# A change to a kernel

A Trainium2 kernel in raw Bass. Each change is traced through the code before it is run; then its result is given, and at the end why.

## The inputs

From the reference program:

~~~python
D_MODEL = 1024
BATCH = 1
SEQ = 256
DEPTH = 1
MEM_LEN = 256
MOBA_HEAD_DIM = 64
MOBA_HEADS = (D_MODEL // 2) // MOBA_HEAD_DIM
MOBA_WIDTH = MOBA_HEADS * MOBA_HEAD_DIM
MOBA_BLOCK = 256
MOBA_TOPK = 3
MOBA_Q_CHUNK = 16
GDN_HEAD_DIM = 128
GDN_HEADS = (D_MODEL // 2) // GDN_HEAD_DIM
GDN_WIDTH = GDN_HEADS * GDN_HEAD_DIM
GDN_CONV = 4
GDN_CHUNK = 64
MIX_WIDTH = MOBA_WIDTH + GDN_WIDTH
IN_SPLITS = [MOBA_WIDTH, MOBA_WIDTH, MOBA_WIDTH, 3 * GDN_WIDTH, GDN_WIDTH, GDN_HEADS, GDN_HEADS]
IN_PROJ_WIDTH = sum(IN_SPLITS)
XATTN_HEADS = 4
XATTN_HEAD_DIM = 128
XATTN_WIDTH = XATTN_HEADS * XATTN_HEAD_DIM
N_EXPERTS = 32
TOP_K = 4
D_FF_EXPERT = D_MODEL
SWIGLU_LIMIT = 7.0
SWIGLU_ALPHA = 1.702
MOE_BLOCK = 128
RMS_EPS = 1e-6
kernel_name = 'hybrid_moba_gdn_moe_block'
_drawn_inputs = setup_inputs
def setup_inputs(seed: int = 0) -> dict:
    key = jax.random.key(seed)
    ks = jax.random.split(key, 32)
    f32 = jnp.float32
    nrm = lambda k, shape, s: jax.random.normal(k, shape, f32) * s
    gain = lambda k, n: 1.0 + 0.01 * jax.random.normal(k, (DEPTH, n), f32)
    L = DEPTH
    dt = jnp.exp(jax.random.uniform(ks[6], (L, GDN_HEADS), f32, np.log(1e-3), np.log(1e-1)))
    return {
        'x': nrm(ks[0], (BATCH, SEQ, D_MODEL), 1.0),
        'mem': nrm(ks[1], (BATCH, MEM_LEN, D_MODEL), 1.0),
        'norm_mix_g': gain(ks[2], D_MODEL),
        'w_in': nrm(ks[3], (L, D_MODEL, IN_PROJ_WIDTH), D_MODEL ** -0.5),
        'gdn_conv_w': nrm(ks[4], (L, GDN_CONV, 3 * GDN_WIDTH), GDN_CONV ** -0.5),
        'gdn_A_log': jnp.log(jax.random.uniform(ks[5], (L, GDN_HEADS), f32, 1.0, 16.0)),
        'gdn_dt_bias': dt + jnp.log(-jnp.expm1(-dt)),
        'gdn_norm_g': gain(ks[7], GDN_HEAD_DIM),
        'moba_norm_g': gain(ks[8], MOBA_WIDTH),
        'w_out': nrm(ks[9], (L, MIX_WIDTH, D_MODEL), MIX_WIDTH ** -0.5),
        'norm_xattn_g': gain(ks[10], D_MODEL),
        'norm_mem_g': gain(ks[11], D_MODEL),
        'xattn_w_q': nrm(ks[12], (L, D_MODEL, XATTN_WIDTH), D_MODEL ** -0.5),
        'xattn_w_kv': nrm(ks[13], (L, D_MODEL, 2 * XATTN_WIDTH), D_MODEL ** -0.5),
        'xattn_w_o': nrm(ks[14], (L, XATTN_WIDTH, D_MODEL), XATTN_WIDTH ** -0.5),
        'norm_ffn_g': gain(ks[15], D_MODEL),
        'router_w': nrm(ks[16], (L, D_MODEL, N_EXPERTS), D_MODEL ** -0.5),
        'router_b': nrm(ks[17], (L, N_EXPERTS), 0.01),
        'w_gate_up': nrm(ks[18], (L, N_EXPERTS, D_MODEL, 2 * D_FF_EXPERT), D_MODEL ** -0.5),
        'b_gate_up': nrm(ks[19], (L, N_EXPERTS, 2 * D_FF_EXPERT), 0.01),
        'w_down': nrm(ks[20], (L, N_EXPERTS, D_FF_EXPERT, D_MODEL), D_FF_EXPERT ** -0.5),
        'b_down': nrm(ks[21], (L, N_EXPERTS, D_MODEL), 0.01),
        'final_norm_g': 1.0 + 0.01 * jax.random.normal(ks[22], (D_MODEL,), f32),
    }
def setup_inputs(seed=0):
    import zlib
    import numpy as np
    out = dict(_drawn_inputs(seed))
    spreads = {}
    factors = {'gdn_norm_g': 5.091,
     'moba_norm_g': 2.737,
     'norm_xattn_g': 8.0,
     'norm_mem_g': 8.0,
     'b_gate_up': 64.0,
     'b_down': 64.0,
     'final_norm_g': 180.434,
     'norm_ffn_g': 8.0,
     'router_b': 27.005}
    for name, (base, spread) in spreads.items():
        noise = np.random.default_rng([zlib.crc32(name.encode()), seed]).standard_normal(out[name].shape)
        drawn = base * np.exp(spread * noise) if base else spread * noise
        out[name] = __import__('jax').numpy.asarray(drawn.astype(out[name].dtype))
    for name, factor in factors.items():
        out[name] = (out[name] * factor).astype(out[name].dtype)
    return out
~~~

## The kernel

This version passes the check below. Parts that the changes do not touch are left out, as marked.

~~~python
from contextlib import ExitStack
import numpy as np
import concourse.bass as bass
from concourse import mybir
F32 = mybir.dt.float32
BF16 = mybir.dt.bfloat16
I32 = mybir.dt.int32
U32 = mybir.dt.uint32
ALU = mybir.AluOpType
ACT = mybir.ActivationFunctionType
AX = mybir.AxisListType
P = 128
HALF = 64
D_MODEL = 1024
SEQ = 256
TILES = SEQ // P
KB = D_MODEL // P
GH = 4
MH = 8
MHD = 64
CHUNK = 64
LEVELS = 6
E = 32
TOPK = 4
SLOTS = 64
PASSES = SEQ // SLOTS
PAIRS = E // 2
# ... lines 28 to 34 stand in the diff
GATHER_BANK, GATED_BANK, GATE_BANK, UP_BANK, ACT_T_BANK, Y_BANK = (0, 5), 6, (1, 3), (2, 4), (0, 5), 6
COMBINE_BANK = {1: 1, 0: 3}
ALPHA = 1.702
W_ORDER = ["gdn_k", "gdn_q", "gdn_v", "mem_k", "moba_v", "moba_q", "moba_k", "gdn_z", "mem_v",
           "out_a", "out_b", "x_q", "x_o"]
PRE = len(W_ORDER)
ROWS = {"mix": 0, "mem": 8, "xattn": 16, "ffn": 24, "moba": 32, "gdn": 36, "conv": 37}
N_ROWS = 37 + 4 * 12
# ... lines 43 to 49 stand in the diff
          "v2", "inter2", "gdn_z.2", "state2", "gdn_z.3", "probs_T1", "pv1", "score2", "v3", "inter3", "intra1",
          "mem_v.0", "probs_T2", "pv2", "score3", "mem_v.1", "probs_T3", "pv3", "mem_v.2",
          "gdn_oT", "moba_oT", "mem_v.3"]
LATE = ["mix_out0", "mix_out1", "x_hT0", "x_q0", "x_hT1", "x_q1", "x_score0", "x_score1", "x_probs_T0", "x_pv0",
        "x_out0", "x_probs_T1", "x_pv1", "x_out1", "f_T0", "logits0", "f_T1", "logits1", "slots", "count"]
def lay_out_jobs():
    jobs, chain = list(EARLY), 1
    for name in MIDDLE:
# ... lines 58 to 61 left out
        elif base.startswith(("score", "probs_T", "pv")):
# ... lines 63 to 66 left out
    jobs += [(name, (n + 2) % 4) for n, name in enumerate(LATE)]
# ... lines 68 to 73 left out
def bass_hybrid_block(nc, x, mem, norm_mix_g, w_in, gdn_conv_w, gdn_A_log, gdn_dt_bias, gdn_norm_g,
                      moba_norm_g, w_out, norm_xattn_g, norm_mem_g, xattn_w_q, xattn_w_kv, xattn_w_o,
                      norm_ffn_g, router_w, router_b, w_gate_up, b_gate_up, w_down, b_down, final_norm_g, out):
    with ExitStack() as ctx:
        sems = {}
        def S(name):
            if name not in sems:
                sems[name] = ctx.enter_context(nc.semaphore(name))
            return sems[name]
        ring = ctx.enter_context(nc.sbuf_tensor("ring", [P, RING * SLOT], F32))
        work = ctx.enter_context(nc.sbuf_tensor("work", [P, 27136], F32))
# ... lines 85 to 93 left out
        X, HT, M1, M2, M3, TOK, ZZ = 0, 2048, 4096, 8192, 10240, 13312, 16384
        QKT, MQ, MK, MV, OM, KM, VM, PP, PT = 17408, 18432, 20480, 21504, 22528, 23552, 24576, 25600, 26368
        x_sb = area(X, TILES, D_MODEL)
        hT = area(HT, KB, SEQ)
        oT = area(HT, KB, SEQ)
        mem_sb = area(M1, TILES, D_MODEL)
# ... lines 100 to 113 left out
        conv = area(M3, 12, SEQ)
# ... lines 115 to 122 left out
        rows = area(ZZ, P)
# ... lines 124 to 128 left out
        o_moba = area(OM, TILES, 512)
# ... lines 130 to 132 left out
        m_pT = area(PT, 2, 384)
# ... lines 134 to 147 left out
        y_sb = area(HT, 2, 512)
        g_T = area(HT + 1024, 2, SEQ)
# ... lines 150 to 161 left out
        ident = tiny(P)
        cols = tiny(N_ROWS)
# ... lines 164 to 166 left out
        w_ba = tiny(64).rearrange("p (a b) -> p a b", b=8)
        iota_s = tiny(SLOTS)
        before = tiny(P, BF16)
        ones = tiny(P, BF16)
        ss, rstd = tiny(TILES), tiny(TILES)
        mem_ss, mem_rstd = tiny(TILES), tiny(TILES)
        sum16, r16 = tiny(16), tiny(16)
        a_log, dt_bias = tiny(GH), tiny(GH)
# ... lines 175 to 180 left out
        table_out = tiny(1)
        count_max, count_i = tiny(1), tiny(1, I32)
        rt = [QKT]
        def routing(*dims):
            n = int(np.prod(dims))
            v = area(rt[0], *dims)
            rt[0] += n
            return v
        logits = routing(TILES, E)
        top8 = routing(TILES, 8)
        top_i = routing(TILES * 8).bitcast(U32).rearrange("p (a b) -> p a b", b=8)
        top_f = routing(TILES, 8)
        top_bias = routing(TILES)
        top_e = routing(TILES, 8)
# ... lines 195 to 204 stand in the diff
        choose = routing(SLOTS).bitcast(BF16).rearrange("p (a b) -> p a b", b=SLOTS)
        def idx_tiles():
            b = M2
            return (work[:, b:b + 128].bitcast(I32), work[:, b + 128:b + 129].bitcast(I32),
                    work[:, b + 256:b + 384].bitcast(I32), work[:, b + 384:b + 390].bitcast(I32),
                    work[:, b + 400:b + 406].bitcast(I32), area(b + 512, P), area(b + 640, 6), area(b + 650, 6))
        ps = ctx.enter_context(nc.psum_tensor("ps", [P, 4096], F32))
        def bank(b):
            return ps[:, 512 * b:512 * b + 512]
        def pair(name):
            p = JOBS[name][0]
            return ps[:, p * 1024:(p + 1) * 1024]
        def blocks(name):
            return pair(name).rearrange("p (b n) -> p b n", n=P)
        def halves(name):
            return pair(name).rearrange("p (b n) -> p b n", n=512)
# ... lines 221 to 224 left out
        def fill_done(ins, name):
            ins.then_inc(S(f"pair_filled{JOBS[name][0]}"), 1)
# ... lines 227 to 229 left out
        def drain_done(ins, name):
            ins.then_inc(S(f"pair_drained{JOBS[name][0]}"), 1)
        def drained(eng, name):
            p, use = JOBS[name]
            eng.wait_ge(S(f"pair_drained{p}"), use + 1)
        steps = {}
        def own(eng, ins, name):
            steps[name] = steps.get(name, 0) + 1
            ins.then_inc(S(name), 1)
            eng.wait_ge(S(name), steps[name])
# ... lines 240 to 249 left out
        def weights_used(ins, name):
            ins.then_inc(S(f"slot_free{W_ORDER.index(name) % RING}"), 1)
        FIRST_RING = PAIR_CHUNKS - len(extra)
        def chunk_place(c, first):
            if first and c in extra:
                return extra[c], f"extra_loaded{c}", None, 0
            if first:
# ... lines 257 to 260 left out
        row = lambda v: v.rearrange("a (b n) -> (a b) n", n=P)
        block = ctx.enter_context(nc.Block())
        @block.sync
        def _(sp):
            wi = w_in[0].rearrange("(k p) n -> p k n", p=P)
            kv = xattn_w_kv[0].rearrange("(k p) n -> p k n", p=P)
            wo = w_out[0].rearrange("(k p) n -> p k n", p=P)
            source = {"moba_q": wi[:, :, 0:512], "moba_k": wi[:, :, 512:1024], "moba_v": wi[:, :, 1024:1536],
                      "gdn_q": wi[:, :, 1536:2048], "gdn_k": wi[:, :, 2048:2560], "gdn_v": wi[:, :, 2560:3072],
                      "gdn_z": wi[:, :, 3072:3584], "mem_k": kv[:, :, 0:512], "mem_v": kv[:, :, 512:1024],
                      "out_a": wo[:, :, 0:512], "out_b": wo[:, :, 512:1024],
                      "x_q": xattn_w_q[0].rearrange("(k p) n -> p k n", p=P),
# ... lines 273 to 279 stand in the diff
                    sp.wait_ge(S(f"slot_free{s}"), n // RING)
# ... lines 281 to 286 stand in the diff
                for c in (0, 1, 2, 3, 6, 4, 7, 8, 5, 9, 10, 11) if first else range(PAIR_CHUNKS):
                    dst, loaded, free, use = chunk_place(c, first)
                    if c < 8:
                        src = gu[c // 4][:, 2 * (c % 4):2 * (c % 4) + 2, :]
                    else:
                        src = dn[(c - 8) // 2][:, 4 * (c % 2):4 * (c % 2) + 4, :]
                    if free:
                        sp.wait_ge(S(free), 2 * before + use)
                    else:
                        sp.wait_ge(S("biases_ready"), 1)
                        if c > min(extra):
                            drained(sp, "x_pv1")
                    sp.dma_start(dst.rearrange("p (k n) -> p k n", n=src.shape[2]), src).then_inc(S(loaded), 16)
            load_pair(0, 0, first=True)
            with sp.Fori(1, PAIRS) as i:
                load_pair(i, i)
            sp.wait_ge(S("count_ready"), 1)
            most = sp.value_load(count_i[0:1, 0:1], min_val=0, max_val=SEQ)
            with sp.If(most > SLOTS):
                with sp.Fori(1, PASSES) as r:
                    with sp.If(most > r * SLOTS):
                        with sp.Fori(0, PAIRS) as i:
                            load_pair(i, sp.snap(r * PAIRS + i))
            for t in range(TILES):
                sp.wait_ge(S("out_ready"), t + 1)
                sp.dma_start(out[0, t * P:(t + 1) * P, :], out_sb[:, t, :]).then_inc(S("out_stored"), 16)
            sp.wait_ge(S("out_stored"), 16 * TILES)
        @block.gpsimd
        def _(pool):
            p_row, p_col = idx_tiles()[0:2]
            own(pool, nc.gpsimd.memset(ident, 0.0), "pool_step")
            nc.gpsimd.affine_select(out=ident, in_=ident, compare_op=ALU.not_equal, fill=1.0, base=0,
                                    pattern=[[-1, P]], channel_multiplier=1).then_inc(S("ident_ready"), 1)
            nc.gpsimd.iota(p_row, pattern=[[1, P]], base=0, channel_multiplier=0)
            nc.gpsimd.iota(p_col, pattern=[[0, 1]], base=0, channel_multiplier=1).then_inc(S("indices_ready"), 1)
            own(pool, nc.gpsimd.memset(tri, 1.0), "pool_step")
            own(pool, nc.gpsimd.affine_select(out=tri, in_=tri, compare_op=ALU.is_ge, fill=0.0, base=0,
                                              pattern=[[1, P]], channel_multiplier=-1), "pool_step")
            nc.gpsimd.memset(tri[0:HALF, HALF:P], 0.0).then_inc(S("tri_ready"), 1)
            own(pool, nc.gpsimd.memset(causal, 0.0), "pool_step")
# ... lines 327 to 333 left out
            own(pool, nc.gpsimd.memset(before, 1.0), "pool_step")
            nc.gpsimd.affine_select(out=before, in_=before, compare_op=ALU.is_gt, fill=0.0, base=0,
# ... lines 336 to 338 left out
            nc.gpsimd.iota(iota_e, pattern=[[1, E]], base=0, channel_multiplier=0,
                           allow_small_or_imprecise_dtypes=True).then_inc(S("iota_e_ready"), 1)
            pool.wait_ge(S("iota_e_ready"), 1)
            for s in range(3):
                nc.gpsimd.iota(part_no[32 * s:32 * s + 32], pattern=[[0, 1]], base=0, channel_multiplier=1,
                               allow_small_or_imprecise_dtypes=True).then_inc(S("part_no_ready"), 1)
# ... lines 345 to 361 stand in the diff
            def root(v, after, count, name):
                act.wait_ge(S(after), count)
                nc.scalar.activation(v, v, ACT.Sqrt).then_inc(S(name), 1)
            def evacuate(name, dst, src):
                filled(act, name)
# ... lines 367 to 373 stand in the diff
            for t in range(TILES):
                root(by_tile(rstd, t), "x_mean", t + 1, "x_root")
            act.wait_ge(S("ab_loaded"), 32)
            nc.scalar.activation(a_log, a_log, ACT.Exp).then_inc(S("rate_ready"), 1)
            for t in range(TILES):
                act.wait_ge(S(f"mem_loaded{t}"), 16)
                squares(mem_sb, tok[:, 8 * t:8 * t + 8, :].rearrange("p a b -> p (a b)"), mem_ss, t, "mem_squared")
            root(mem_rstd, "mem_mean", 1, "mem_root")
            def silu_conv(n, name):
                drained(act, name)
                c = conv[:, 4 * n:4 * n + 4, :]
                nc.scalar.activation(c, c, ACT.Silu).then_inc(S("conv_silu"), 1)
            silu_conv(0, "gdn_k")
            filled(act, "gdn_ba")
            ba = pair("gdn_ba").rearrange("p (t n) -> p t n", n=512)
# ... lines 389 to 395 left out
            silu_conv(1, "gdn_q")
# ... lines 397 to 400 left out
            evacuate("k_T", k_T, blocks("k_T"))
            evacuate("q_T", q_T, blocks("q_T"))
            act.wait_ge(S("decay_args"), 1)
            nc.scalar.activation(decay, decay, ACT.Exp, scale=-1.0).then_inc(S("decay_ready"), 1)
# ... lines 405 to 412 stand in the diff
                for h in range(2):
                    n = 2 * (2 * hp + h)
                    nc.scalar.activation(m_p[:, h, 0:P], m_p[:, h, 0:P], ACT.Exp, bias=m_bias[:, 2 * h:2 * h + 1],
# ... lines 416 to 420 left out
            for name in MIDDLE:
# ... lines 422 to 424 left out
                elif name.startswith("probs_T"):
                    filled(act, name)
                    drain_done(nc.scalar.copy(m_pT, halves(name)[:, :, 0:384]), name)
                elif name.startswith("swap") and name != "swap0":
                    evacuate(name, swap, blocks(name))
                elif name == "moba_v.3":
                    evacuate(base, mv_sb, halves(base))
                elif name == "moba_q.3":
# ... lines 433 to 435 left out
                    q4 = pair(base).rearrange("p (b n) -> p b n", n=SEQ)
                    nc.scalar.copy(mq4[0:HALF, :, 0, :], q4[0:HALF])
                    drain_done(nc.scalar.copy(mq4[HALF:P, :, 1, :], q4[HALF:P]), base)
                elif name == "moba_k.3":
                    evacuate(base, mk_T, pair(base).rearrange("p (b n) -> p b n", n=SEQ))
                elif name == "gdn_z.3":
                    filled(act, base)
                    drain_done(nc.scalar.activation(z_sb, blocks(base), ACT.Silu), base)
                elif name == "u":
                    evacuate("u", u_sb, blocks("u"))
                elif name == "w_T":
                    evacuate("w_T", w_T, blocks("w_T"))
                elif name == "intra0":
                    evacuate("intra0", o_gdn[:, 0:4, :], blocks("intra0")[:, 0:4, :])
# ... lines 450 to 455 stand in the diff
            drained(act, "moba_oT")
            for s in range(3):
                act.dma_start(bias_raw[32 * s:32 * s + E, 0:2048], b_gate_up[0]).then_inc(S("bias_loaded"), 16)
                act.dma_start(bias_raw[32 * s:32 * s + E, 2048:3072], b_down[0]).then_inc(S("bias_loaded"), 16)
            act.dma_start(router_sb, router_w[0].rearrange("(k p) n -> p k n", p=P)).then_inc(S("router_loaded"), 16)
            act.dma_start(router_bias, router_b[0].partition_broadcast(P)).then_inc(S("router_loaded"), 16)
            act.wait_ge(S("bias_loaded"), 96)
            nc.scalar.copy(bias_hi[0:96, :], bias_raw[0:96, :]).then_inc(S("bias_high"), 1)
            for t in range(TILES):
                drained(act, f"mix_out{t}")
                squares(x_sb, xn[:, t, :], ss, t, "x1_squared")
# ... lines 467 to 474 left out
            load_table(ACT.Exp)
# ... lines 476 to 510 left out
            def expert(n, b):
# ... lines 512 to 514 left out
                nc.scalar.copy(act_T, bank(b).rearrange("p (b n) -> p b n", n=P)).then_inc(S("act_T_ready"), 1)
# ... lines 516 to 526 left out
            act.dma_start(final_gain, final_norm_g.partition_broadcast(P)).then_inc(S("final_gain_loaded"), 16)
# ... lines 528 to 534 left out
        def _(v):
            def step(ins):
                own(v, ins, "dve_step")
            v.wait_ge(S("indices_ready"), 1)
            p_row, p_col, j_sh, i_sh, i_bit, j_f, i_f, b_f = idx_tiles()
            for l in range(LEVELS):
                nc.vector.tensor_single_scalar(i_sh[:, l:l + 1], p_col, l, ALU.logical_shift_right) \
                    .then_inc(S("dve_step"), 1)
            steps["dve_step"] = LEVELS
            v.wait_ge(S("dve_step"), LEVELS)
# ... lines 545 to 552 left out
            def mean(acc, dst, n, after, count, name):
                v.wait_ge(S(after), count)
                nc.vector.tensor_scalar(dst, acc, 1.0 / n, EPS, ALU.mult, ALU.add).then_inc(S(name), 1)
# ... lines 556 to 574 left out
            drain_done(nc.vector.tensor_copy(cols, pair("const_cols")[:, 0:N_ROWS]), "const_cols")
# ... lines 576 to 585 left out
            def convolve(n, name):
                filled(v, name)
                src = pair(name).rearrange("p (b n) -> p b n", n=SEQ)
                for j in (3, 2, 1, 0):
                    back = 3 - j
                    for b in range(4):
# ... lines 592 to 595 left out
                        if j == 3:
                            ins = nc.vector.tensor_scalar(dst, src[:, b, :], w, None, ALU.mult)
                        else:
                            ins = nc.vector.scalar_tensor_tensor(dst, src[:, b, 0:SEQ - back], w, dst,
# ... lines 600 to 602 left out
                        elif b == 3:
                            drain_done(ins, name)
# ... lines 605 to 607 left out
            v.wait_ge(S("ab_loaded"), 32)
# ... lines 609 to 611 left out
            drain_done(nc.vector.tensor_tensor(t8(sp_v), ba[:, :, GH:2 * GH], over_t(dt_bias), ALU.add), "gdn_ba")
# ... lines 613 to 615 left out
            nc.vector.tensor_scalar(sp_e, sp_e, 1.0, None, ALU.add).then_inc(S("softplus_sum"), 1)
# ... lines 617 to 627 left out
            drain_done(nc.vector.tensor_copy(g_cum, pair("cum_g")[:, 0:8]), "cum_g")
# ... lines 629 to 642 left out
            nc.vector.tensor_scalar(r16, sum16, EPS, None, ALU.add).then_inc(S("l2_sums"), 1)
# ... lines 644 to 673 left out
            v.wait_ge(S("ident_ready"), 1)
# ... lines 675 to 685 left out
            def next_state(n):
                if n:
# ... lines 688 to 691 left out
                    drain_done(nc.vector.tensor_tensor(state, state, blocks(f"state{n}")[:, 0:4, :], ALU.add),
# ... lines 693 to 708 left out
            def moba_scores(name, n):
# ... lines 710 to 714 left out
                for h in range(2):
                    ins = nc.vector.tensor_tensor(p3[:, h], s3[:, h], causal, ALU.add)
                drain_done(ins, name)
# ... lines 718 to 723 left out
            def moba_outputs(name, n):
# ... lines 725 to 727 left out
                for t in range(TILES):
                    dst = o_moba[:, t, P * n:P * n + P].rearrange("p (h d) -> p h d", d=MHD)
                    src = halves(name)[:, t, 0:P].rearrange("p (h d) -> p h d", d=MHD)
                    ins = nc.vector.tensor_tensor(dst, src, spread(m_inv[:, 4 * n + t:4 * n + 4:2], MHD), ALU.mult)
                drain_done(ins, name)
            for name in MIDDLE[:MIDDLE.index("gdn_oT")]:
# ... lines 734 to 744 left out
                elif name.startswith("solve_T"):
# ... lines 746 to 748 left out
                elif name.startswith("solve"):
# ... lines 750 to 752 left out
                elif name.startswith("score"):
                    moba_scores(name, n)
                elif name.startswith("pv"):
                    moba_outputs(name, n)
                elif name.startswith("v"):
                    new_values(n)
                elif name.startswith("inter"):
                    inter(n)
                elif name.startswith("state"):
                    next_state(n)
                elif name == "intra0":
                    drained(v, name)
                    add_inter(1)
                elif name == "intra1":
# ... lines 767 to 787 stand in the diff
            filled(v, "gdn_oT")
            drain_done(nc.vector.tensor_scalar(oT[:, 4:8, :], pair("gdn_oT").rearrange("p (b n) -> p b n", n=SEQ),
                                               cols[:, ROWS["gdn"]:ROWS["gdn"] + 1], None, ALU.mult), "gdn_oT")
            filled(v, "moba_oT")
            drain_done(nc.vector.tensor_tensor(oT[:, 0:4, :], pair("moba_oT").rearrange("p (b n) -> p b n", n=SEQ),
                                               spread(cols[:, ROWS["moba"]:ROWS["moba"] + 4], SEQ), ALU.mult),
# ... lines 794 to 797 left out
            def residual(name, t):
                filled(v, name)
                drain_done(nc.vector.tensor_tensor(x_sb[:, t, :], x_sb[:, t, :], pair(name), ALU.add), name)
                drained(v, name)
            for t in range(TILES):
# ... lines 803 to 805 left out
                gained_T(f"x_hT{t}", hT, t, "xattn")
# ... lines 807 to 840 left out
            def choose_experts(t):
                name = f"logits{t}"
                filled(v, name)
                drain_done(nc.vector.tensor_tensor(logits[:, t, :], pair(name)[:, 0:E], router_bias, ALU.add), name)
                drained(v, name)
                step(nc.vector.max(top8[:, t, :], logits[:, t, :]))
                nc.vector.tensor_scalar(top_bias[:, t:t + 1], top8[:, t, 0:1], -1.0, None, ALU.mult) \
                    .then_inc(S("top_bias_ready"), 1)
                step(nc.vector.max_index(top_i[:, t, :], top8[:, t, :], logits[:, t, :]))
                step(nc.vector.tensor_copy(top_f[:, t, :], top_i[:, t, :]))
                for j in range(TOPK):
                    ins = nc.vector.tensor_scalar(hit[:, TOPK * t + j, :], iota_e, top_f[:, t, j:j + 1], None,
                                                  ALU.is_equal)
                step(ins)
                step(nc.vector.tensor_reduce(chosen[:, t, :], hit[:, TOPK * t:TOPK * t + TOPK, :].rearrange(
                    "p j e -> p e j"), AX.X, ALU.add))
                nc.vector.tensor_copy(chosen_b[:, t, :], chosen[:, t, :]).then_inc(S("chosen_ready"), 1)
# ... lines 858 to 860 left out
            gained_T("f_T0", hT, 0, "ffn")
# ... lines 862 to 866 left out
            v.wait_ge(S("iota_e_ready"), 1)
            choose_experts(0)
            gained_T("f_T1", hT, 1, "ffn")
            split_low(0)
# ... lines 871 to 897 stand in the diff
                drain_done(nc.vector.tensor_reduce(count_max, pair("count")[:, 0:E], AX.X, ALU.max), "count")
                drained(v, "count")
                nc.vector.tensor_copy(count_i, count_max).then_inc(S("count_ready"), 1)
                v.wait_ge(S("count_ready"), 1)
                return v.value_load(count_i[0:1, 0:1], min_val=0, max_val=SEQ)
            v.wait_ge(S("part_no_ready"), 3)
            v.wait_ge(S("iota_ready"), 1)
            def pick_pair(i):
                for k in range(2):
                    for t in range(TILES):
                        ins = nc.vector.tensor_scalar(pick[k][:, t, :], iota_s, slot_m[:, t, bass.ds(2 * i + k, 1)],
                                                      None, ALU.is_equal)
                ins.then_inc(S("picked"), 1)
            def pick_gated_pair(i):
                for t in range(TILES):
                    for q, k in enumerate((0, 1, 0)):
                        ins = nc.vector.tensor_scalar(
                            pick_gated[:, t, SLOTS * q:SLOTS * q + SLOTS], iota_s,
                            slot_m[:, t, bass.ds(2 * i + k, 1)], gates[:, t, bass.ds(2 * i + k, 1)],
                            ALU.is_equal, ALU.mult)
                ins.then_inc(S("gated_picked"), 1)
            def choose_pair(done):
                for k in range(2):
                    nc.vector.tensor_scalar(choose[0:96, k, :], part_no[0:96].to_broadcast([96, SLOTS]),
                                            expert_no[0:96], float(k), ALU.subtract, ALU.is_equal) \
                        .then_inc(S("expert_chosen"), 1)
                nc.vector.tensor_scalar(expert_no[0:96], expert_no[0:96], 2.0, None, ALU.add) \
                    .then_inc(S("expert_stepped"), 1)
            def gathered(k, n):
                v.wait_ge(S("gather_filled"), n)
                nc.vector.tensor_tensor(xg_T[k], bank(GATHER_BANK[k]).rearrange("p (b n) -> p b n", n=SLOTS),
                                        spread(cols[:, ROWS["ffn"]:ROWS["ffn"] + KB], SLOTS), ALU.mult) \
                    .then_inc(S("gathered"), 1)
            def swiglu(k, n):
                v.wait_ge(S("gate_up_filled"), n)
                v.wait_ge(S("act_T_filled"), n)
                nc.vector.tensor_scalar(gate_sb, bank(GATE_BANK[k]), LIMIT, None, ALU.min) \
                    .then_inc(S("gate_clipped"), 1)
                nc.vector.tensor_scalar(up_sb, bank(UP_BANK[k]), LIMIT, -LIMIT, ALU.min, ALU.max) \
                    .then_inc(S("up_clipped"), 1)
                v.wait_ge(S("gate_clipped"), n)
                v.wait_ge(S("up_clipped"), n)
                nc.vector.scalar_tensor_tensor(up_sb, up_sb, 1.0, gate_sb, ALU.add, ALU.mult) \
                    .then_inc(S("up_gated"), 1)
# ... lines 942 to 949 stand in the diff
                pick_pair(0)
                most = before_gates()
                choose_pair(0)
# ... lines 953 to 983 stand in the diff
            v.sem_inc(S("y_ready"), 1)
            v.sem_inc(S("combined"), 1)
            most = expert_pass(0, gates_and_count)
            with v.If(most > SLOTS):
                with v.Fori(1, PASSES) as r:
# ... lines 989 to 994 left out
            for t in range(TILES):
                invert(rstd[:, t:t + 1], "x3_root", t + 1)
                nc.vector.scalar_tensor_tensor(out_sb[:, t, :], x_sb[:, t, :], rstd[:, t:t + 1], final_gain,
                                               ALU.mult, ALU.mult).then_inc(S("out_ready"), 1)
        @block.tensor
        def _(pe):
            def turn(name, dst, src, n_in=P):
                return nc.tensor.transpose(dst, src, ident[0:n_in, 0:n_in])
            def turn_tokens(name, src, after, count):
# ... lines 1004 to 1006 left out
                for k in range(KB):
                    last = turn(name, blocks(name)[:, k, :], src[:, t, k * P:(k + 1) * P])
# ... lines 1009 to 1022 left out
            pe.wait_ge(S("ident_ready"), 1)
            take(pe, "const_cols")
            pe.wait_ge(S("rows_loaded"), 16 * len(ROWS))
# ... lines 1026 to 1030 left out
            def decay_inputs():
                take(pe, "gdn_ba")
                pe.wait_ge(S("w_ba_loaded"), 16)
# ... lines 1034 to 1134 left out
            for name in MIDDLE:
# ... lines 1136 to 1145 left out
                elif name.startswith("swap"):
                    pe.wait_ge(S("level_ready"), n + 1)
                    drained(pe, "swap0" if n == 1 else f"solve_T{n - 1}")
# ... lines 1149 to 1279 left out
            drained(pe, "mem_v")
# ... lines 1281 to 1295 left out
            nc.tensor.matmul(pair("slots")[:, E:2 * E], ones, chosen_b[:, 0, :], start=True, stop=False)
            fill_done(nc.tensor.matmul(pair("slots")[:, E:2 * E], before, chosen_b[:, 1, :],
                                       start=False, stop=True), "slots")
# ... lines 1299 to 1306 left out
            def gather(k, n):
                dst = bank(GATHER_BANK[k])
                for b in range(KB):
                    for s in range(3):
                        for t in range(TILES):
                            last = nc.tensor.matmul(dst[:, SLOTS * b:SLOTS * b + SLOTS],
                                                    split[s][:, t, b * P:(b + 1) * P], pick[k][:, t, :],
                                                    start=(s == 0 and t == 0), stop=(s == 2 and t == TILES - 1))
                last.then_inc(S("gather_filled"), 1)
            low, high = slice(0, HALF), slice(HALF, P)
            def chunk_landed(c, before, first):
                place, loaded, free, use = chunk_place(c, first)
                pe.wait_ge(S(loaded), 32 * before + 16 * (use + 1))
                return place, free
            def gate_up(k, before, first):
# ... lines 1322 to 1332 left out
                for q, (b, p) in enumerate(((GATE_BANK[k], low), (GATE_BANK[k], high),
                                            (UP_BANK[k], low), (UP_BANK[k], high))):
                    last = nc.tensor.matmul(bank(b)[p], choose[0:96, k, :], bias_hi[0:96, 512 * q:512 * q + 512],
                                            start=False, stop=True)
                last.then_inc(S("gate_up_filled"), 1)
            def act_turned(k, n):
                pe.wait_ge(S("act_ready"), n)
                for b in range(4):
                    last = turn("", bank(ACT_T_BANK[k])[:, P * b:P * b + P], up_sb[:, P * b:P * b + P])
                last.then_inc(S("act_T_filled"), 1)
            def down(k, n, before, first):
                pe.wait_ge(S("act_T_ready"), n)
                places = ((0, low), (1, high)) if k == 0 else ((0, high), (1, low))
                for c in range(2):
                    place, free = chunk_landed(8 + 2 * k + c, before, first)
                    w = place.rearrange("p (k n) -> p k n", n=D_MODEL)
                    for b in range(4):
                        for q, (y, p) in enumerate(places):
                            last = nc.tensor.matmul(bank(Y_BANK + y)[p], act_T[:, b, HALF * c:HALF * c + HALF],
                                                    w[:, b, 512 * q:512 * q + 512],
                                                    start=(c == 0 and b == 0), stop=False)
                    if free:
                        last.then_inc(S(free), 1)
                for q, (y, p) in enumerate(places):
# ... lines 1357 to 1375 stand in the diff
                down(0, n, before, first)
                act_turned(1, m)
                down(1, m, before, first)
                pe.wait_ge(S("y_ready"), before + 2)
                for t in (1, 0):
                    b = COMBINE_BANK[t]
                    for q in range(2):
# ... lines 1383 to 1403 stand in the diff
            with pe.If(most > SLOTS):
                with pe.Fori(1, PASSES) as r:
                    with pe.If(most > r * SLOTS):
                        expert_pass(r)
_INS = ["x", "mem", "norm_mix_g", "w_in", "gdn_conv_w", "gdn_A_log", "gdn_dt_bias", "gdn_norm_g", "moba_norm_g",
        "w_out", "norm_xattn_g", "norm_mem_g", "xattn_w_q", "xattn_w_kv", "xattn_w_o", "norm_ffn_g", "router_w",
        "router_b", "w_gate_up", "b_gate_up", "w_down", "b_down", "final_norm_g"]
_OUTS = [((1, SEQ, D_MODEL), "float32")]
def kernel(**inputs):
# ... lines 1413 to 1416 left out
    for name in _INS:
        a = np.ascontiguousarray(inputs[name])
        arrays[f"in_{name}"] = a
        args.append(nc.dram_tensor(f"in_{name}", a.shape, mybir.dt.from_np(a.dtype), kind="ExternalInput").ap())
    for i, (shape, dtype) in enumerate(_OUTS):
        args.append(nc.dram_tensor(f"out_{i}", shape, mybir.dt.from_np(np.dtype(dtype)), kind="ExternalOutput").ap())
# ... lines 1423 to 1425 left out
~~~

## The check

Each version is built for the chip and then run in the instruction-level simulator with its race detector on. The run must end, and the outputs must be finite and agree with the reference within bounds. A version can fail by a data race, a semaphore race, a deadlock, NaN or inf, wrong values, a read of memory that it has not written, or a refusal by the build. The simulator fills memory that was never written with NaN and refuses most reads of bytes that still belong to an earlier tile.

## Change 1, to the kernel above

~~~diff
--- before.py
+++ after.py
@@ -28,7 +28,6 @@
 RING = 6
 SLOT = 4096
 PAIR_CHUNKS = 12
-PICKS = PAIRS + 1
 EPS = 1e-6
 NEG = -1.0e30
 LIMIT = 7.0
@@ -43,7 +42,7 @@
 EARLY = [("const_cols", 3), ("x_T0", 0), ("x_T1", 1), ("gdn_k", 2), ("gdn_ba", 3), ("gdn_q", 0), ("mem_T0", 1),
          ("tok_k", 3), ("mem_T1", 2), ("gdn_v", 3), ("tok_q", 1), ("cum_g", 2), ("row_g", 0), ("mem_k", 2),
          ("k_T", 1), ("q_T", 0), ("kk", 1), ("qk", 0), ("tok_v", 3)]
-MIDDLE = ["moba_v.0", "swap0", "swap1", "moba_v.1", "solve_T1", "solve1", "moba_v.2", "swap2", "moba_v.3",
+MIDDLE = ["swap0", "moba_v.0", "swap1", "moba_v.1", "solve_T1", "solve1", "moba_v.2", "swap2", "moba_v.3",
           "solve_T2", "solve2", "moba_q.0", "swap3", "moba_q.1", "solve_T3", "solve3", "moba_q.2", "swap4",
           "moba_q.3", "solve_T4", "solve4", "moba_k.0", "moba_k.1", "swap5", "moba_k.2", "solve_T5", "moba_k.3",
           "u", "w_T", "score0", "state0", "gdn_z.0", "v1", "inter1", "probs_T0", "state1", "gdn_z.1", "pv0", "intra0", "score1",
@@ -195,10 +194,10 @@
         top_s = routing(TILES)
         top_w = routing(TILES, 8)
         hit = routing(TILES * TOPK, E)
-        gates = routing(TILES, E + 2)
+        gates = routing(TILES, E)
         chosen = routing(TILES, E)
         chosen_b = routing(TILES * E // 2).bitcast(BF16).rearrange("p (a b) -> p a b", b=E)
-        slot_m = routing(TILES, E + 2)
+        slot_m = routing(TILES, E)
         iota_e = routing(E)
         router_sb = routing(KB, E)
         router_bias = routing(E)
@@ -273,7 +272,11 @@
                       "x_o": xattn_w_o[0].rearrange("(k p) n -> p k n", p=P)}
             for t in range(TILES):
                 sp.dma_start(x_sb[:, t, :], x[0, t * P:(t + 1) * P, :]).then_inc(S(f"x_loaded{t}"), 16)
-            sp.wait_ge(S("rows_loaded"), 16 * len(ROWS))
+            for name, src in (("mix", row(norm_mix_g)), ("mem", row(norm_mem_g)), ("xattn", row(norm_xattn_g)),
+                              ("ffn", row(norm_ffn_g)), ("moba", row(moba_norm_g)), ("gdn", gdn_norm_g),
+                              ("conv", gdn_conv_w[0].rearrange("j (c p) -> (j c) p", p=P))):
+                r = ROWS[name]
+                sp.dma_start(rows[r:r + src.shape[0], :], src).then_inc(S("rows_loaded"), 16)
             for n, name in enumerate(W_ORDER):
                 s = n % RING
                 if n >= RING:
@@ -281,6 +284,14 @@
                 src = source[name]
                 sp.dma_start(slot(s).rearrange("p (k n) -> p k n", n=src.shape[2]), src) \
                     .then_inc(S(f"slot_loaded{s}"), 16)
+                if n == 0:
+                    sp.dma_start(w_ba, w_in[0, :, 3584:3592].rearrange("(k p) n -> p k n", p=P)) \
+                        .then_inc(S("w_ba_loaded"), 16)
+                    sp.dma_start(a_log, gdn_A_log[0].partition_broadcast(P)).then_inc(S("ab_loaded"), 16)
+                    sp.dma_start(dt_bias, gdn_dt_bias[0].partition_broadcast(P)).then_inc(S("ab_loaded"), 16)
+                    for t in range(TILES):
+                        sp.dma_start(mem_sb[:, t, :], mem[0, t * P:(t + 1) * P, :]) \
+                            .then_inc(S(f"mem_loaded{t}"), 16)
             def load_pair(i, before, first=False):
                 gu = [w_gate_up[0, bass.ds(2 * i + k, 1)].rearrange("e (k p) n -> p (e k) n", p=P) for k in range(2)]
                 dn = [w_down[0, bass.ds(2 * i + k, 1)].rearrange("e (k p) n -> p (e k) n", p=P) for k in range(2)]
@@ -345,17 +356,6 @@
                 pool.wait_ge(S("part_no_ready"), s + 1)
         @block.scalar
         def _(act):
-            for name, src in (("mix", row(norm_mix_g)), ("mem", row(norm_mem_g)), ("xattn", row(norm_xattn_g)),
-                              ("ffn", row(norm_ffn_g)), ("moba", row(moba_norm_g)), ("gdn", gdn_norm_g),
-                              ("conv", gdn_conv_w[0].rearrange("j (c p) -> (j c) p", p=P))):
-                r = ROWS[name]
-                act.dma_start(rows[r:r + src.shape[0], :], src).then_inc(S("rows_loaded"), 16)
-            act.dma_start(a_log, gdn_A_log[0].partition_broadcast(P)).then_inc(S("ab_loaded"), 16)
-            act.dma_start(dt_bias, gdn_dt_bias[0].partition_broadcast(P)).then_inc(S("ab_loaded"), 16)
-            act.dma_start(w_ba, w_in[0, :, 3584:3592].rearrange("(k p) n -> p k n", p=P)) \
-                .then_inc(S("w_ba_loaded"), 16)
-            for t in range(TILES):
-                act.dma_start(mem_sb[:, t, :], mem[0, t * P:(t + 1) * P, :]).then_inc(S(f"mem_loaded{t}"), 16)
             def squares(src, junk, acc, t, name):
                 nc.scalar.activation(junk, src[:, t, :], ACT.Square, accum_out=acc[:, t:t + 1]) \
                     .then_inc(S(name), 1)
@@ -367,7 +367,9 @@
                 drain_done(nc.scalar.copy(dst, src), name)
             by_tile = lambda v, t: v[:, t:t + 1]
             def load_table(func):
-                own(act, nc.scalar.activation(table_out, cols[:, 0:1], func), "table_loaded")
+                own(act, nc.scalar.activation(table_out, ident[:, 0:1], func), "table_loaded")
+            act.wait_ge(S("ident_ready"), 1)
+            load_table(ACT.Sqrt)
             for t in range(TILES):
                 act.wait_ge(S(f"x_loaded{t}"), 16)
                 squares(x_sb, xn[:, t, :], ss, t, "x_squared")
@@ -405,8 +407,8 @@
             nc.scalar.activation(decay_T, decay_T, ACT.Exp).then_inc(S("decay_ready"), 1)
             nc.scalar.activation(k_decay, k_decay, ACT.Exp).then_inc(S("decay_ready"), 1)
             nc.scalar.activation(e_last, e_last, ACT.Exp).then_inc(S("decay_ready"), 1)
+            silu_conv(2, "gdn_v")
             evacuate("mem_k", km_T, pair("mem_k").rearrange("p (b n) -> p b n", n=SEQ))
-            silu_conv(2, "gdn_v")
             evacuate("tok_v", tok_v, blocks("tok_v"))
             def moba_probs(hp):
                 act.wait_ge(S("moba_bias"), hp + 1)
@@ -450,6 +452,9 @@
                 elif name == "intra1":
                     evacuate("intra1", o_gdn[:, 4:8, :], blocks("intra1")[:, 0:4, :])
             root(r16[:, 0:8], "gdn_mean", 1, "gdn_root")
+            drained(act, "pv3")
+            for t in range(TILES):
+                squares(o_moba, work[:, PP + 512 * t:PP + 512 * t + 512], sum16[:, 8:8 + TILES], t, "moba_squared")
             root(ss, "moba_mean", 1, "moba_root")
             evacuate("mem_v", vm_sb, halves("mem_v"))
             drained(act, "gdn_oT")
@@ -767,21 +772,15 @@
                     drained(v, name)
                     add_inter(2)
                     add_inter(3)
-                elif name == "mem_v.1":
+                if name == "score3":
                     step(nc.vector.tensor_tensor(square[:, 0:8, :], o_gdn, o_gdn, ALU.mult))
                     step(nc.vector.tensor_reduce(sum16[:, 0:8], square[:, 0:8, :], AX.X, ALU.add))
                     nc.vector.tensor_scalar(r16[:, 0:8], sum16[:, 0:8], 1.0 / P, EPS, ALU.mult, ALU.add) \
                         .then_inc(S("gdn_mean"), 1)
-            drained(v, "pv3")
-            sq = m_pT.rearrange("p a b -> p (a b)")[:, 0:512]
-            drained(v, "probs_T3")
-            for t in range(TILES):
-                step(nc.vector.tensor_tensor(sq, o_moba[:, t, :], o_moba[:, t, :], ALU.mult))
-                step(nc.vector.tensor_reduce(sum16[:, 8 + t:9 + t], sq, AX.X, ALU.add))
-            mean(sum16[:, 8:8 + TILES], ss, 512, "dve_step", steps["dve_step"], "moba_mean")
             drained(v, "gdn_z")
             invert(r16[:, 0:8], "gdn_root")
             step(nc.vector.tensor_tensor(o_gdn, o_gdn, spread(r16[:, 0:8], P), ALU.mult))
+            mean(sum16[:, 8:8 + TILES], ss, 512, "moba_squared", TILES, "moba_mean")
             nc.vector.tensor_tensor(o_gdn, o_gdn, z_sb, ALU.mult).then_inc(S("gdn_gated"), 1)
             invert(ss, "moba_root")
             normalise(o_moba, o_moba, ss, "moba_normed")
@@ -871,27 +870,25 @@
             split_rest(1)
             choose_experts(1)
             split_low(1)
-            step(nc.vector.memset(slot_m[:, :, E:E + 2], 0.0))
             filled(v, "slots")
             drain_done(nc.vector.scalar_tensor_tensor(
-                slot_m[:, :, 0:E], pair("slots")[:, 0:TILES * E].rearrange("p (t e) -> p t e", e=E), 1.0, chosen,
+                slot_m, pair("slots")[:, 0:TILES * E].rearrange("p (t e) -> p t e", e=E), 1.0, chosen,
                 ALU.add, ALU.mult), "slots")
             drained(v, "slots")
             step(nc.vector.tensor_scalar(slot_m, slot_m, 1.0, None, ALU.subtract))
             def gates_and_count():
                 v.wait_ge(S("top_exp"), TILES)
-                step(nc.vector.memset(gates[:, :, E:E + 2], 0.0))
                 step(nc.vector.reciprocal(top_s, top_s))
                 step(nc.vector.tensor_tensor(top_w[:, :, 0:TOPK], top_e[:, :, 0:TOPK], spread(top_s, TOPK),
                                              ALU.mult))
                 for j in range(TOPK):
                     for t in range(TILES):
                         if j == 0:
-                            ins = nc.vector.tensor_scalar(gates[:, t, 0:E], hit[:, TOPK * t, :], top_w[:, t, 0:1],
+                            ins = nc.vector.tensor_scalar(gates[:, t, :], hit[:, TOPK * t, :], top_w[:, t, 0:1],
                                                           None, ALU.mult)
                         else:
                             ins = nc.vector.scalar_tensor_tensor(
-                                gates[:, t, 0:E], hit[:, TOPK * t + j, :], top_w[:, t, j:j + 1], gates[:, t, 0:E],
+                                gates[:, t, :], hit[:, TOPK * t + j, :], top_w[:, t, j:j + 1], gates[:, t, :],
                                 ALU.mult, ALU.add)
                     step(ins)
                 filled(v, "count")
@@ -942,8 +939,31 @@
                 v.wait_ge(S("up_gated"), n)
                 v.wait_ge(S("gate_sigmoid"), n)
                 nc.vector.tensor_tensor(up_sb, up_sb, sig_sb, ALU.mult).then_inc(S("act_ready"), 1)
+            def pair_of_experts(r, i, before, n, m, last):
+                v.wait_ge(S("gated_T_filled"), before + 1)
+                nc.vector.tensor_copy(g_T, bank(GATED_BANK).rearrange("p (a b) -> p a b", b=SEQ)) \
+                    .then_inc(S("gated_T_ready"), 1)
+                swiglu(0, n)
+                swiglu(1, m)
+                if not last:
+                    pick_pair(i + 1)
+                    pick_gated_pair(i + 1)
+                v.wait_ge(S("down_filled"), m)
+                nc.vector.tensor_copy(y_sb, ps[:, 512 * Y_BANK:512 * Y_BANK + 1024].rearrange(
+                    "p (a b) -> p a b", b=512)).then_inc(S("y_ready"), 1)
+                for k, t in enumerate((1, 0)):
+                    v.wait_ge(S("combine_filled"), 2 * before + k + 1)
+                    b = COMBINE_BANK[t]
+                    nc.vector.tensor_tensor(x_sb[:, t, :], x_sb[:, t, :], ps[:, 512 * b:512 * b + 1024],
+                                            ALU.add).then_inc(S("combined"), 1)
+                    v.wait_ge(S("combined"), 2 * before + k + 2)
+                if not last:
+                    v.wait_ge(S("expert_stepped"), PAIRS * r + i + 1)
+                    choose_pair(i + 1)
+                    gathered(0, v.snap(E * r + 2 * i + 3))
+                    gathered(1, v.snap(E * r + 2 * i + 4))
             def expert_pass(r, before_gates):
-                first = 2 * PICKS * r
+                first = E * r
                 nc.vector.memset(expert_no[0:96], 0.0).then_inc(S("expert_reset"), 1)
                 v.wait_ge(S("expert_reset"), r + 1)
                 v.wait_ge(S("slots_moved"), r)
@@ -953,31 +973,13 @@
                 gathered(0, v.snap(first + 1))
                 pick_gated_pair(0)
                 gathered(1, v.snap(first + 2))
-                with v.Fori(0, PAIRS) as i:
-                    n = v.snap(r * E + 2 * i + 1)
-                    m = v.snap(r * E + 2 * i + 2)
-                    before = v.snap(r * PAIRS + i)
-                    v.wait_ge(S("gated_T_filled"), before + 1)
-                    nc.vector.tensor_copy(g_T, bank(GATED_BANK).rearrange("p (a b) -> p a b", b=SEQ)) \
-                        .then_inc(S("gated_T_ready"), 1)
-                    swiglu(0, n)
-                    swiglu(1, m)
-                    pick_pair(i + 1)
-                    pick_gated_pair(i + 1)
-                    v.wait_ge(S("down_filled"), m)
-                    nc.vector.tensor_copy(y_sb, ps[:, 512 * Y_BANK:512 * Y_BANK + 1024].rearrange(
-                        "p (a b) -> p a b", b=512)).then_inc(S("y_ready"), 1)
-                    for k, t in enumerate((1, 0)):
-                        v.wait_ge(S("combine_filled"), 2 * before + k + 1)
-                        b = COMBINE_BANK[t]
-                        nc.vector.tensor_tensor(x_sb[:, t, :], x_sb[:, t, :], ps[:, 512 * b:512 * b + 1024],
-                                                ALU.add).then_inc(S("combined"), 1)
-                        v.wait_ge(S("combined"), 2 * before + k + 2)
-                    v.wait_ge(S("expert_stepped"), PICKS * r + i + 1)
-                    choose_pair(i + 1)
-                    gathered(0, v.snap(first + 2 * i + 3))
-                    gathered(1, v.snap(first + 2 * i + 4))
-                v.wait_ge(S("expert_stepped"), PICKS * r + PICKS)
+                with v.Fori(0, PAIRS - 1) as i:
+                    pair_of_experts(r, i, v.snap(r * PAIRS + i), v.snap(r * E + 2 * i + 1),
+                                    v.snap(r * E + 2 * i + 2), False)
+                i = PAIRS - 1
+                pair_of_experts(r, i, v.snap(r * PAIRS + i), v.snap(r * E + 2 * i + 1), v.snap(r * E + 2 * i + 2),
+                                True)
+                v.wait_ge(S("expert_stepped"), PAIRS * r + PAIRS)
                 nc.vector.tensor_scalar(slot_m, slot_m, float(SLOTS), None, ALU.subtract) \
                     .then_inc(S("slots_moved"), 1)
                 return most
@@ -1357,19 +1359,19 @@
                     last = nc.tensor.matmul(bank(Y_BANK + y)[p], choose[0:96, k, :],
                                             bias_hi[0:96, 2048 + 512 * q:2560 + 512 * q], start=False, stop=True)
                 last.then_inc(S("down_filled"), 1)
-            def pair_of_experts(r, i, before, n, m, first):
-                pe.wait_ge(S("gathered"), 2 * PICKS * r + 2 * i + 1)
-                pe.wait_ge(S("expert_chosen"), 2 * PICKS * r + 2 * i + 2)
+            def pair_of_experts(r, i, before, n, m, first=False, last=False):
+                pe.wait_ge(S("gathered"), E * r + 2 * i + 1)
+                pe.wait_ge(S("expert_chosen"), E * r + 2 * i + 2)
                 pe.wait_ge(S("combined"), 2 * before + 1)
                 gate_up(0, before, first)
-                pe.wait_ge(S("gated_picked"), PICKS * r + i + 1)
+                pe.wait_ge(S("gated_picked"), PAIRS * r + i + 1)
                 pe.wait_ge(S("y_ready"), before + 1)
                 for o in range(2):
                     for t in range(TILES):
                         last = turn("", bank(GATED_BANK)[:, SEQ * o + P * t:SEQ * o + P * t + P],
                                     pick_gated[:, t, HALF * o:HALF * o + P])
                 last.then_inc(S("gated_T_filled"), 1)
-                pe.wait_ge(S("gathered"), 2 * PICKS * r + 2 * i + 2)
+                pe.wait_ge(S("gathered"), E * r + 2 * i + 2)
                 gate_up(1, before, first)
                 act_turned(0, n)
                 pe.wait_ge(S("gated_T_ready"), before + 1)
@@ -1383,21 +1385,25 @@
                         last = nc.tensor.matmul(bank(b + q), g_T[:, q, P * t:P * t + P], y_sb[:, q, :],
                                                 start=True, stop=True)
                     last.then_inc(S("combine_filled"), 1)
-                pe.wait_ge(S("picked"), PICKS * r + i + 2)
-                gather(0, 0)
-                gather(1, 0)
+                if not last:
+                    pe.wait_ge(S("picked"), PAIRS * r + i + 2)
+                    gather(0, 0)
+                    gather(1, 0)
             def expert_pass(r, first=False):
-                pe.wait_ge(S("picked"), PICKS * r + 1)
+                pe.wait_ge(S("picked"), PAIRS * r + 1)
                 gather(0, 0)
                 gather(1, 0)
                 drained(pe, "count")
                 pe.wait_ge(S("count_ready"), 1)
                 pe.wait_ge(S("biases_ready"), 1)
                 if first:
-                    pair_of_experts(r, 0, 0, 1, 2, True)
-                with pe.Fori(1 if first else 0, PAIRS) as i:
+                    pair_of_experts(r, 0, 0, 1, 2, first=True)
+                with pe.Fori(1 if first else 0, PAIRS - 1) as i:
                     pair_of_experts(r, i, pe.snap(r * PAIRS + i), pe.snap(r * E + 2 * i + 1),
-                                    pe.snap(r * E + 2 * i + 2), False)
+                                    pe.snap(r * E + 2 * i + 2))
+                i = PAIRS - 1
+                pair_of_experts(r, i, pe.snap(r * PAIRS + i), pe.snap(r * E + 2 * i + 1), pe.snap(r * E + 2 * i + 2),
+                                last=True)
             pe.sem_inc(S("act_T_filled"), 1)
             expert_pass(0, first=True)
             most = pe.value_load(count_i[0:1, 0:1], min_val=0, max_val=SEQ)
~~~

### Trace

1. The diff, hunk by hunk.
 - `PICKS` is deleted; the bases of the wait counts become `PAIRS * r` and `E * r`.
 - `MIDDLE` puts `swap0` ahead of `moba_v.0`.
 - `gates` and `slot_m` shrink from `E + 2` to `E` columns.
 - The seven row loads, `w_ba`, `a_log`, `dt_bias` and `mem_sb` move from the scalar queue to the sync queue; semaphores `rows_loaded`, `w_ba_loaded`, `ab_loaded`, `mem_loaded{t}`.
 - `load_table` reads `ident` instead of `cols`, and a Sqrt table load is added at the start.
 - `silu_conv(2, "gdn_v")` moves before the `mem_k` evacuation.
 - The MoBA squares move from Vector (`m_pT` scratch) to Scalar (scratch at `PP`), with `moba_squared`.
 - The GDN mean moves from `mem_v.1` to `score3`.
 - The two padding memsets are dropped.
 - Vector gets `pair_of_experts(..., last)`, a loop of 15 trips and a peeled last pair.
 - Tensor gets `first=False, last=False`, a guarded pair of gathers, and the same peel.

2. Row loads. The removed `sp.wait_ge(S("rows_loaded"), 16 * len(ROWS))` only delayed the sync queue. Seven DMAs of +16 give 112, and the PE waits for `16 * len(ROWS)` = 112. `conv` ends at row 37 + 48 = 85 = `N_ROWS`. `ab_loaded` receives 2 × 16 and is awaited at 32; `w_ba_loaded` receives 16; each `mem_loaded{t}` receives 16. Every wait is for the full total, as the Trainium skill's DMA page requires for a completion. Closed.

3. `load_table`. The new read is `ident[:, 0:1]`. The writers are the pool's memset, awaited through `own`, then `affine_select`, which increments `ident_ready`. `act.wait_ge(S("ident_ready"), 1)` precedes the first use. Closed by that line.

4. `silu_conv(2, "gdn_v")` before `mem_k`. It waits for `drained(act, "gdn_v")`, which Vector's convolution gives. In `EARLY`, `gdn_v` on pair 3 is filled before `mem_k` on pair 2, so its fill does not need the later evacuation. Whether Vector waits for something else between lies in omitted lines. Nothing printed forms a cycle.

5. `MIDDLE` order. Every printed consumer iterates `MIDDLE` itself and `JOBS` is computed from it. The pair assignment is partly left out, so nothing is concluded beyond that.

6. MoBA squares. Does the Scalar scratch hit live data? `PP + 512 * t` covers 25600..26624, and `m_pT` begins at `PT` = 26368, so t = 1 overlaps it. The reader of `m_pT` is the PE's pv3. `drained(act, "pv3")` waits for Vector's drain, which follows pv3's fill. The probabilities at `PP` were read by the probs_T3 transposes, whose result the Scalar engine has copied out before pv3. `o_moba` is complete too, since `moba_outputs` writes it before `drain_done`. The two junk ranges are disjoint. Closed by `drained(act, "pv3")`.

7. Is there a cycle between the means? Vector issues `gdn_mean` at score3, before pv3 in its loop. Scalar finishes its `MIDDLE` loop, takes `gdn_mean`, then pv3, then squares. Vector later waits for `gdn_root`, then for `moba_squared` at `TILES` = 2, which two activations supply. `root(ss...)` follows. No cycle. At score3, `o_gdn` is final: intra1 stands earlier in `MIDDLE` and runs `add_inter(3)`. The location of `square` is left out.

8. Counts after `PICKS`. In Vector, `pick_pair(0)` plus `pick_pair(i + 1)` for i = 0..14 gives 16 `picked` per pass; `gated_picked` is the same. `choose_pair` runs 16 times: `expert_chosen` rises by 32 = `E`, `expert_stepped` by 16. `gathered` is meant to rise by 2 + 30 = 32. The highest column read is 2·15 + 1 = 31, so dropping the two padding columns is in bounds. PE bases `E * r`, `PAIRS * r` agree with these. On paper the arithmetic closes, provided the PE issues 32 gathers per pass.

9. Does it? In the PE body the signature is `def pair_of_experts(r, i, before, n, m, first=False, last=False)`. The body then runs `last = turn("", bank(GATED_BANK)[...], pick_gated[...])` and, in the combine loop, `last = nc.tensor.matmul(bank(b + q), ...)`. Both assign the parameter itself, since it is a local name of the same function. The gathers follow under `if not last:`. At that point `last` is the instruction returned by the final combine matmul, the object on which `last.then_inc(S("combine_filled"), 1)` was just called. An ordinary Python object is true, so `not last` is False.

10. Could the shadowing be limited to a nested scope? `gate_up`, `act_turned` and `down` have their own local `last`, and those do not matter. The two assignments quoted in step 9 stand directly in `pair_of_experts`, so they do. The block with `pe.wait_ge(S("picked"), PAIRS * r + i + 2)`, `gather(0, 0)` and `gather(1, 0)` is therefore never traced: not in the peeled pair 0, not in the `Fori` body, not in the last pair.

11. By hand for r = 0. The PE's `expert_pass` issues two gathers, so `gather_filled` = 2. Vector runs `gathered(0, 1)` and `gathered(1, 2)`, so `gathered` = 2. The PE's pair 0 waits for `gathered` at 1 and 2, which pass; it does gate_up, down and combine, then skips the gathers. Vector's trip i = 0 (`last` is a plain False there, and its body never rebinds it) runs `choose_pair(1)` and then `gathered(0, v.snap(E * r + 2 * i + 3))`: a wait for `gather_filled` ≥ 3, with the value at 2.

12. The PE goes on to i = 1 and meets `pe.wait_ge(S("gathered"), E * r + 2 * i + 1)` = 3, with the value at 2. Only Vector's `gathered` increments that semaphore, and Vector waits for the PE. The only printed increment of `gather_filled` is inside `gather`. Both engines wait for ever. A middle trip, i = 8, or the last pair is never reached.

13. Vector's helper has its own `last` parameter, but its body assigns only `b`, so its guard works and the Vector waits do exist. The mismatch is one-sided, and a stall rather than a stale read results, because Vector's wait precedes the read of the gather banks.

14. Weighing. The hang at the second expert pair is certain on every schedule. Earlier hunks show no printed race; the omitted pair layout and the address of `square` leave a small remainder. The forecast is a deadlock in the first expert pass: Vector at `gather_filled` ≥ 3 and the PE at `gathered` ≥ 3.

Verdict before the run: it deadlocks (chance of passing: 3 in 100).

### Result

The version deadlocked.

~~~text
DeadlockException: Deadlock detected!
simulate(): machine quiescent with 7 timeline(s) still parked — deadlock:
  Core 0: DVE waits for PE, PE waits for DVE.
  The program has branches, so an instruction said to be still to come may never run.
  Core 0: DVE is stuck at I-1307 (TensorTensor, kernel.py:925): gather_filled (Sem222) is 2 and must be >= 3. PE I-3315 (Matmult, kernel.py:1314) would add 1, but comes 323 instructions after I-2933, where PE is stuck; 1 more instruction would add to it.
  Core 0: PE is stuck at I-2933 (RegisterAlu, just before kernel.py:1331): gathered (Sem223) is 2 and must be >= 3. DVE I-1307 (TensorTensor, kernel.py:925) would add 1, but DVE is stuck at it; 5 more instructions would add to it.
  Core 0: ACT is stuck at I-572 (Activation, kernel.py:518): gate_clipped (Sem189) is 2 and must be >= 3. DVE I-1212 (TensorScalarPtr, kernel.py:931) adds 1 on each pass of its loop, and DVE is stuck in that loop at I-1307; 7 more instructions would add to it.
  Core 0: SP is stuck at I-3751 (FusedRegOps, just before kernel.py:310): slot_free4 (Sem117) is 3 and must be >= 4. PE I-2948 (Matmult, kernel.py:1331) would add 1, but comes 10 instructions after I-2933, where PE is stuck; 7 more instructions would add to it.
  Core 0: PL is stuck at I-3742 (EventSemaphore, just after kernel.py:354): barrier_Pool_Activation_PE_DVE_SP_gather (Sem96) is 0 and must be >= 4. SP I-3739 (Drain, just after kernel.py:323) would add 1, but comes 61 instructions after I-3751, where SP is stuck; 3 more instructions would add to it.
~~~

## Trying a fix

Step 9 found it: the PE helper rebinds its flag `last`. DVE's I-1307 sees `gather_filled` at 2, needing 3; PE at I-2933 sees `gathered` at 2, needing 3. The flag needs its own name; Vector's helper never rebinds its own.

~~~diff
--- before.py
+++ after.py
@@ -1360,5 +1360,5 @@
                                             bias_hi[0:96, 2048 + 512 * q:2560 + 512 * q], start=False, stop=True)
                 last.then_inc(S("down_filled"), 1)
-            def pair_of_experts(r, i, before, n, m, first=False, last=False):
+            def pair_of_experts(r, i, before, n, m, first=False, final=False):
                 pe.wait_ge(S("gathered"), E * r + 2 * i + 1)
                 pe.wait_ge(S("expert_chosen"), E * r + 2 * i + 2)
@@ -1386,5 +1386,5 @@
                                                 start=True, stop=True)
                     last.then_inc(S("combine_filled"), 1)
-                if not last:
+                if not final:
                     pe.wait_ge(S("picked"), PAIRS * r + i + 2)
                     gather(0, 0)
@@ -1404,5 +1404,5 @@
                 i = PAIRS - 1
                 pair_of_experts(r, i, pe.snap(r * PAIRS + i), pe.snap(r * E + 2 * i + 1), pe.snap(r * E + 2 * i + 2),
-                                last=True)
+                                final=True)
             pe.sem_inc(S("act_T_filled"), 1)
             expert_pass(0, first=True)
~~~

Nothing assigns `final`, so the PE emits 2 gathers at the start of a pass and 2 after each of its first 15 pairs: 32, matching Vector's 32 `gathered` calls. The last pair emits none and waits for no seventeenth pick. The patch takes no space. What remains is a race or value fault in the later expert pairs or passes, which the stall kept from running; the printed counts and bank reuse show none. Chance of passing: 91 in 100.

The patched version passed the check.

The run confirms that, with the guard reading a parameter that the body does not rebind, the kernel ends and its outputs agree with the reference; the patched version was not run on a chip. The patch cures the fault, adds no waiting beyond the change's own and gives up no part of it. The other hunks were not tested alone, and the result does not say whether the passes guarded by `most > SLOTS` ran.

## Why change 1 failed

The deciding rule is Python name binding, seen in the code: a parameter is a local name of the helper, and an assignment in the body replaces its value for every later read. In the kernel before the change the gathers were unconditional, so rebinding `last` was harmless. A chip would stall as well: the emitted streams hold the waits, and no gather that would satisfy them precedes the wait at which the PE is stuck.

The trace in hindsight. The forecast was right. Steps 9 and 10 decided it, by finding the parameter rebound before its guard; steps 11 and 12 give exactly the two waits and values in the message. Step 13 is false in "its body assigns only `b`": the body also binds `k` and `t` through `for k, t in enumerate((1, 0))`, though `last` stays untouched. Steps 4 to 7 rested partly on left-out lines: what else Vector waits for around the `gdn_v` convolution, the pair layout, the readers of the probabilities at `PP`, and the place of `square`. The patched version keeps those edits and passed, so for the simulator those doubts are closed. The trace named no second fault, and the runs showed none.

To carry over. When a helper branches on a flag parameter, check that its body does not assign that name, for whatever value, before the guard. Then count the increments under the guard against the other engine's waits.
